# A change to a kernel

A Trainium2 kernel in raw Bass. Each change is traced through the code before it is run; then its result is given, and at the end why.

## The inputs

From the reference program:

~~~python
D_MODEL = 1024
BATCH = 1
SEQ = 512
DEPTH = 1
CHUNK = 64
HEAD_DIM = 64
SWA_Q_HEADS = 8
SWA_KV_HEADS = 2
SWA_WINDOW = 128
WINDOW_CHUNKS = SWA_WINDOW // CHUNK
SWA_BLOCK = 128
FOX_HEADS = 4
SB_HEADS = 4
ATTN_BLOCK = 128
MIX_HEADS = SWA_Q_HEADS + FOX_HEADS + SB_HEADS
MIX_WIDTH = MIX_HEADS * HEAD_DIM
A_Q = SWA_Q_HEADS * HEAD_DIM
A_KV = SWA_KV_HEADS * HEAD_DIM
B_W = FOX_HEADS * HEAD_DIM
C_W = SB_HEADS * HEAD_DIM
IN_SPLITS = (A_Q, A_KV, A_KV, B_W, B_W, B_W, FOX_HEADS, C_W, C_W, C_W)
IN_WIDTH = A_Q + 2 * A_KV + 3 * B_W + FOX_HEADS + 3 * C_W
N_EXPERTS = 32
TOP_K = 4
D_EXPERT = D_MODEL
SWIGLU_LIMIT = 7.0
SWIGLU_ALPHA = 1.702
EXPERT_BLOCK = 256
EPS = 1e-5
kernel_name = "hybrid_chunk_causal_swa_fox_stickbreak_moe"
_drawn_inputs = setup_inputs
def setup_inputs(seed: int = 0) -> dict:
    key = jax.random.key(seed)
    ks = jax.random.split(key, 20)
    nrm = lambda k, shape, s: jax.random.normal(k, shape, jnp.float32) * s
    d = D_MODEL
    return {
        "x": nrm(ks[0], (BATCH, SEQ, d), 1.0),
        "c": nrm(ks[1], (BATCH, d), 1.0),
        "norm1_gain": 1.0 + nrm(ks[2], (DEPTH, d), 0.05),
        "norm2_gain": 1.0 + nrm(ks[3], (DEPTH, d), 0.05),
        "ada_w": nrm(ks[4], (DEPTH, d, 6 * d), 0.5 * d ** -0.5),
        "ada_b": nrm(ks[5], (DEPTH, 6 * d), 0.02),
        "w_in": nrm(ks[6], (DEPTH, d, IN_WIDTH), d ** -0.5),
        "attn_sinks": nrm(ks[7], (DEPTH, SWA_Q_HEADS), 1.0),
        "forget_bias": 1.0 + nrm(ks[8], (DEPTH, FOX_HEADS), 0.5),
        "mix_out_gain": 1.0 + nrm(ks[9], (DEPTH, MIX_WIDTH), 0.05),
        "w_out": nrm(ks[10], (DEPTH, MIX_WIDTH, d), MIX_WIDTH ** -0.5),
        "router_w": nrm(ks[11], (DEPTH, d, N_EXPERTS), d ** -0.5),
        "router_b": nrm(ks[12], (DEPTH, N_EXPERTS), 0.01),
        "expert_w_gate_up": nrm(ks[13], (DEPTH, N_EXPERTS, d, 2 * D_EXPERT), d ** -0.5),
        "expert_b_gate_up": nrm(ks[14], (DEPTH, N_EXPERTS, 2 * D_EXPERT), 0.02),
        "expert_w_down": nrm(ks[15], (DEPTH, N_EXPERTS, D_EXPERT, d), D_EXPERT ** -0.5),
        "expert_b_down": nrm(ks[16], (DEPTH, N_EXPERTS, d), 0.02),
        "final_gain": 1.0 + nrm(ks[17], (d,), 0.05),
    }
def setup_inputs(seed=0):
    import zlib
    import numpy as np
    out = dict(_drawn_inputs(seed))
    spreads = {}
    factors = {'attn_sinks': 64.0,
     'mix_out_gain': 2.738,
     'router_b': 12.698,
     'expert_b_gate_up': 8.0,
     'expert_b_down': 21.518}
    for name, (base, spread) in spreads.items():
        noise = np.random.default_rng([zlib.crc32(name.encode()), seed]).standard_normal(out[name].shape)
        drawn = base * np.exp(spread * noise) if base else spread * noise
        out[name] = __import__('jax').numpy.asarray(drawn.astype(out[name].dtype))
    for name, factor in factors.items():
        out[name] = (out[name] * factor).astype(out[name].dtype)
    return out
~~~

## The kernel

This version passes the check below. Parts that the changes do not touch are left out, as marked.

~~~python
from contextlib import ExitStack
import concourse.bass as bass
from concourse import mybir
F32 = mybir.dt.float32
F32R = mybir.dt.float32r
I32 = mybir.dt.int32
U32 = mybir.dt.uint32
ALU = mybir.AluOpType
ACT = mybir.ActivationFunctionType
AX = mybir.AxisListType
P = 128
SEQ, D = 512, 1024
NT, NK = SEQ // P, D // P
HD = 64
CW = 512
SWA_Q, SWA_KV, FOX, SB = 8, 2, 4, 4
HEADS = SWA_Q + FOX + SB
NE, TOPK = 32, 4
# ... lines 19 to 21 left out
LIMIT, ALPHA, EPS = 7.0, 1.702, 1e-5
NEG = -1e30
QSCALE = HD ** -0.5
SLOTS = 6
KQ = 2
SPLITS = 8
GU_CHUNKS, DN_CHUNKS = 2 * D // CW, D // CW
CHUNKS = GU_CHUNKS + DN_CHUNKS
UPC = NK // KQ
UNITS = CHUNKS * UPC
POOL_Q = 1
USEMS = 8
# ... lines 34 to 38 left out
KB = 1024
def build_program(nc, x, c, norm1_gain, norm2_gain, ada_w, ada_b, w_in, attn_sinks, forget_bias,
                  mix_out_gain, w_out, router_w, router_b, w_gu, b_gu, w_dn, b_dn, final_gain, out):
    ctx = ExitStack()
    with ctx:
        base = (nc.sbuf_base + 31) // 32 * 32
        def at(name, shape, dt, offset):
            return nc.alloc_sbuf_tensor_at(name, shape, dt, offset=base + offset)
        ring = at("ring", [P, SLOTS, NK, CW], F32, 0)
        cursor = [96 * KB]
# ... lines 49 to 55 left out
        ident = small("ident", [P, P], F32)
# ... lines 57 to 69 left out
        my_slot = small("my_slot", [P, NT, TOPK], F32)
        my_slot_i = small("my_slot_i", [P, NT, TOPK], I32)
        gate = small("gate", [P, NT, TOPK], F32)
# ... lines 73 to 79 stand in the diff
        o = at("o", [P, NT, D], F32, R0)
        h2_row = at("h2_row", [P, NT, D], F32, R0)
        mod1 = at("mod1", [P, 2 * D], F32, R1)
        cumf_row = at("cumf_row", [P, FOX, SEQ], F32, R1)
        alibi = at("alibi", [P, 4, P], F32, R1 + 10 * KB)
        c_rep = at("c_rep", [P, NK, P], F32, R1 + 12 * KB)
        ada_acc = at("ada_acc", [P, 2, CW], F32, R1)
        stay_from = at("stay_from", [P, SEQ + 8], F32, R1 + 12 * KB)
        hT = at("hT", [P, NK, SEQ], F32, R2)
        oT = at("oT", [P, NK, SEQ], F32, R2)
        h2T = at("h2T", [P, NK, SEQ], F32, R2)
# ... lines 91 to 103 left out
        gain = at("gain", [P, D], F32, R4)
        h_row = at("h_row", [P, 2, D], F32, R4 + 4 * KB)
# ... lines 106 to 114 left out
        low_strict = at("low_strict", [P, P], F32, R4 + 18 * KB + 512)
        causal_add = at("causal_add", [P, P], F32, R4 + 19 * KB)
        tail = R4 + 20 * KB
        flog = at("flog", [P, NT, FOX], F32, tail)
        fwork = at("fwork", [P, NT, FOX], F32, tail + 64)
        fbias = at("fbias", [P, FOX], F32, tail + 128)
        cumf_col = at("cumf_col", [P, NT, FOX], F32, tail + 160)
        mrow = at("mrow", [P, 40, 4], F32, tail + 224)
        tail2 = R3 + 37 * KB + 544
        sinkd = at("sinkd", [P, 8, 4], F32, tail2)
        lrow = at("lrow", [P, 8, 4], F32, tail2 + 128)
# ... lines 126 to 135 stand in the diff
        top = at("top", [P, NT, 8], F32, R3 + 33 * KB + 640)
        topi = at("topi", [P, NT, 8], U32, R3 + 33 * KB + 768)
        topf = at("topf", [P, NT, TOPK], F32, R3 + 33 * KB + 896)
        hot = at("hot", [P, NT, TOPK, NE], F32, R3 + 34 * KB + 128)
# ... lines 140 to 142 left out
        rest = R2
        hot_w = at("hot_w", [P, NT, TOPK, NE], F32, rest)
# ... lines 145 to 156 left out
        def moe(name, shape, dt):
            size = 4
            for s in shape[1:]:
                size *= s
            t = at(name, shape, dt, m[0])
            m[0] += size
            return t
        w_hi = moe("w_hi", [P, SPLITS, KQ, CW], F32R)
        w_lo = moe("w_lo", [P, SPLITS, KQ, CW], F32R)
        aT_hi = moe("aT_hi", [P, NK, P], F32R)
        aT_lo = moe("aT_lo", [P, NK, P], F32R)
# ... lines 168 to 177 stand in the diff
        bgu_hi = moe("bgu_hi", [P, CW], F32R)
# ... lines 179 to 190 stand in the diff
        bank = [ctx.enter_context(nc.psum_tensor(f"bank{i}", [P, 512], F32)) for i in range(8)]
        y_dram = nc.dram_tensor("y_slots", [SEQ * TOPK + P, D], F32, kind="Internal").ap()
        h2_dram = nc.dram_tensor("h2_rows", [SEQ, D], F32, kind="Internal").ap()
        res_dram = nc.dram_tensor("residual", [NT, P, D], F32, kind="Internal").ap()
        mod_dram = nc.dram_tensor("mod_row_dram", [1, 4 * D], F32, kind="Internal").ap()
        def sem(name):
            return ctx.enter_context(nc.semaphore(name))
        ring_loaded = [sem(f"ring_loaded{i}") for i in range(SLOTS)]
        (consts, c_in, x_got, gain_got, mod1_bias, small_got, late_got, x_again, bdn_got, bgu_got) = (sem(n) for n in (
            "consts", "c_in", "x_got", "gain_got", "mod1_bias", "small_got", "late_got", "x_again", "bdn_got", "bgu_got"))
        dve_chain, act_chain = sem("dve_chain"), sem("act_chain")
        c_sig, c_ready = sem("c_sig"), sem("c_ready")
        ssq_ready, var_ready, std_ready = sem("ssq_ready"), sem("var_ready"), sem("std_ready")
        ada_done, ada_read = sem("ada_done"), sem("ada_read")
        h_ready, ht_done, ht_read = sem("h_ready"), sem("ht_done"), sem("ht_read")
        proj_done, proj_read = sem("proj_done"), sem("proj_read")
# ... lines 207 to 213 stand in the diff
        hss_ready, hstd_ready, o_norm, ot_done, ot_read = (sem(n) for n in ("hss_ready", "hstd_ready", "o_norm", "ot_done", "ot_read"))
        mix_done, mix_read, x2_ready = sem("mix_done"), sem("mix_read"), sem("x2_ready")
        h2_ready, h2t_done, h2t_read, h2_stored = (sem(n) for n in ("h2_ready", "h2t_done", "h2t_read", "h2_stored"))
        router_done, gate_z, gate_e, gates_ready, mask_ready, rank_done, tables_ready = (sem(n) for n in (
            "router_done", "gate_z", "gate_e", "gates_ready", "mask_ready", "rank_done", "tables_ready"))
        bdn_ready = sem("bdn_ready")
        gt_done, gt_read, gb_done, gb_read, resid_ready, res_stored, bgu_ready = (sem(n) for n in (
            "gt_done", "gt_read", "gb_done", "gb_read", "resid_ready", "res_stored", "bgu_ready"))
        split_hi = [sem(f"split_hi{i}") for i in range(USEMS)]
        split_lo = [sem(f"split_lo{i}") for i in range(USEMS)]
        unit_used = [sem(f"unit_used{i}") for i in range(USEMS)]
        pick_step, pick_ready, pick_e_ready = sem("pick_step"), sem("pick_ready"), sem("pick_e_ready")
        ids_done, ids_ready, x_rows_got, xt_done, xt_hi_ready, xt_lo_ready = (sem(n) for n in (
            "ids_done", "ids_ready", "x_rows_got", "xt_done", "xt_hi_ready", "xt_lo_ready"))
        glu_ready = sem("glu_ready")
        lin_ready = [sem(f"lin_ready{i}") for i in range(GU_CHUNKS)]
        sig_ready = sem("sig_ready")
        prod_ready = sem("prod_ready")
        act_ready = [sem(f"act_ready{i}") for i in range(GU_CHUNKS)]
        at_done = [sem(f"at_done{i}") for i in range(GU_CHUNKS)]
        at_hi_ready = [sem(f"at_hi_ready{i}") for i in range(GU_CHUNKS)]
        at_lo_ready = [sem(f"at_lo_ready{i}") for i in range(GU_CHUNKS)]
        y_ready = [sem(f"y_ready{i}") for i in range(DN_CHUNKS)]
        y_stored = sem("y_stored")
        experts_over = sem("experts_over")
        fin_got, acc_step, fin_ss, fin_var, fin_std, fin_ready = (sem(n) for n in (
            "fin_got", "acc_step", "fin_ss", "fin_var", "fin_std", "fin_ready"))
        y_got = [sem(f"y_got{i}") for i in range(NT)]
        out_stored = [sem(f"out_stored{i}") for i in range(2)]
# ... lines 243 to 271 left out
        proj_chunk, ada2_chunk = [], []
# ... lines 273 to 292 left out
        def slot_at(g):
            return g % RING0
# ... lines 295 to 312 left out
        ATT = [("swa", ch, 0) for ch in range(SEQ // HD)]
# ... lines 314 to 317 left out
        NU = len(ATT)
# ... lines 319 to 358 left out
        def _(pool):
# ... lines 360 to 389 left out
            for m in range(len(ada2_chunk)):
# ... lines 391 to 396 left out
                pool.dma_start(mod_row[:, m % 2], ada_b[:, (4 + m) * CW:(5 + m) * CW]).then_inc(bias_got[m % 2], 16)
            for m in range(len(ada2_chunk) - 2, len(ada2_chunk)):
                pool.wait_ge(row_ready, m + 1)
                pool.dma_start(mod_dram[:, m * CW:(m + 1) * CW], mod_row[:, m % 2]).then_inc(row_stored, 16)
# ... lines 401 to 408 left out
            def split_low(j):
                ch, q = divmod(j, UPC)
                g.tensor_tensor(w_lo[:, j % SPLITS], ring[:, slot_of(ch), KQ * q:KQ * q + KQ, :],
                                w_hi[:, j % SPLITS].bitcast(F32), ALU.subtract).then_inc(split_lo[j % USEMS], 1)
# ... lines 413 to 416 left out
            for ch in range(LEAD):
                pool.wait_ge(split_hi[ch * UPC + POOL_Q], 1)
                split_low(ch * UPC + POOL_Q)
            n_passes = pool.value_load(passes_i[0:1, 0:1], min_val=NE, max_val=MAX_PASSES)
            with pool.Fori(0, n_passes) as p:
                p1, p2 = pool.snap(p + 1), pool.snap(p + 2)
                nth = [pool.snap(p * GU_CHUNKS + (ch + 1)) for ch in range(GU_CHUNKS)]
                turn = turns(pool, p)
                for step in range(1, CHUNKS + 1):
# ... lines 426 to 439 stand in the diff
                    pool.wait_ge(split_hi[j % USEMS], turn[j // USEMS])
                    split_low(j % UNITS)
            pool.wait_ge(experts_over, 1)
            for n in range(NT):
                for k in range(TOPK):
                    g.indirect_dma_start(
                        out=ring[:, n].rearrange("p a b -> p (a b)")[:, k * D:(k + 1) * D], out_offset=None,
                        in_=y_dram[0:SEQ * TOPK, :], in_offset=bass.IndirectOffsetOnAxis(ap=my_slot_i[:, n, k:k + 1], axis=0),
                        bounds_check=SEQ * TOPK - 1, oob_is_err=True).then_inc(y_got[n], 16)
        @block.scalar
        def _(sc):
            a = nc.scalar
            chain = [0]
            def link(ins):
                chain[0] += 1
                ins.then_inc(act_chain, 1)
# ... lines 456 to 467 stand in the diff
            for n in range(NT):
                if n >= 1:
                    sc.wait_ge(ssq_ready, n)
                a.activation(h_row[:, 0], x_in[:, n], ACT.Square, accum_out=ssq[:, n:n + 1]).then_inc(ssq_ready, 1)
            sc.wait_ge(var_ready, 1)
            a.activation(rstd[:, 0:4], ssq[:, 4:8], ACT.Sqrt).then_inc(std_ready, 1)
            for n in range(NT):
# ... lines 475 to 481 stand in the diff
                link(a.activation(fwork[:], fwork[:], ACT.Exp, scale=-1.0))
                a.activation(fwork[:], fwork[:], ACT.Ln, bias=1.0).then_inc(fl_ready, 1)
            def transposed(u):
                kind, n, _ = ATT[u]
                rows = HD if (kind, n) == ("swa", 0) else P
                cols = SEQ if kind == "swa" else (n + 1) * P
                sc.wait_ge(pt_done, u + 1)
                if u >= AB:
                    sc.wait_ge(pv_done, u - AB + 1)
                a.copy(probT[0:rows, u % AB, 0:cols], pt_bank(u)[0:rows, 0:cols]).then_inc(pt_read, 1)
            def outputs(u):
                kind, n, h = ATT[u]
                if kind == "swa" and n % 2 == 1:
                    sc.wait_ge(pv_done, u + 1)
                    a.copy(o[:, n // 2, 0:512], bank[4 + (n // 2) % 2][:]).then_inc(o_read_a, 1)
                if kind == "sb" and h == SB - 1:
                    sc.wait_ge(pv_done, u + 1)
                    a.copy(o[:, n, 768:1024], bank[4 + n % 2][:, 0:256]).then_inc(o_read_a, 1)
# ... lines 500 to 552 left out
            for n in range(NT):
# ... lines 554 to 556 left out
                a.activation(osq[:], resid[:, n], ACT.Square, accum_out=ssq[:, n:n + 1]).then_inc(ssq_ready, 1)
# ... lines 558 to 563 left out
            a.activation(gate[:], gate[:], ACT.Exp).then_inc(gate_e, 1)
            a.activation(warm[:], ident[:, 0:8], ACT.Sigmoid)
            def split_high(j):
                ch, q = divmod(j, UPC)
                a.copy(w_hi[:, j % SPLITS], ring[:, slot_of(ch), KQ * q:KQ * q + KQ, :]).then_inc(split_hi[j % USEMS], 1)
            def tokens_high(value):
                sc.wait_ge(xt_done, value)
                a.copy(xT_hi[:, 0:4], bank[6][:].rearrange("p (k t) -> p k t", k=4))
                a.copy(xT_hi[:, 4:8], bank[7][:].rearrange("p (k t) -> p k t", k=4)).then_inc(xt_hi_ready, 1)
            def act_high(ch, p1, p2):
# ... lines 574 to 582 stand in the diff
            for j in range(UPC):
                split_high(j)
            tokens_high(1)
# ... lines 586 to 591 stand in the diff
            n_passes = sc.value_load(passes_i[0:1, 0:1], min_val=NE, max_val=MAX_PASSES)
            with sc.Fori(0, n_passes) as p:
# ... lines 594 to 600 stand in the diff
                    if ch <= GU_CHUNKS:
                        sc.wait_ge(glu_ready, nth[ch - 1])
                        a.activation(sig[:, (ch - 1) % 2], glu[:, (ch - 1) % 2], ACT.Sigmoid,
                                     scale=ALPHA).then_inc(sig_ready, 1)
                    sc.wait_ge(ring_loaded[slot_of(cc)], loaded[load0[cc] + (ch + LEAD - 1) // CHUNKS])
                    for q in range(UPC):
                        j = (ch + LEAD - 1) * UPC + q
                        sc.wait_ge(unit_used[j % USEMS], turn[j // USEMS])
                        split_high(cc * UPC + q)
                        if ch <= GU_CHUNKS and q == 1:
# ... lines 611 to 623 stand in the diff
                    sc.wait_ge(y_ready[hf], p2)
                sc.dma_start(y_at, y_row[:]).then_inc(y_stored, 16)
            stored = sc.snap(n_passes * 16 + 16)
            split_past = sc.snap(n_passes * UTURNS + 1)
            for j in range(USEMS):
                sc.wait_ge(split_lo[j], split_past)
# ... lines 630 to 639 stand in the diff
                sc.wait_ge(fin_var, n + 1)
                a.activation(rstd[:, n:n + 1], ssq[:, 4 + n:5 + n], ACT.Sqrt).then_inc(fin_std, 1)
                sc.wait_ge(fin_ready, n + 1)
# ... lines 643 to 646 left out
        def _(ve):
            v = nc.vector
            chain = [0]
            def link(ins):
                chain[0] += 1
                ins.then_inc(dve_chain, 1)
                ve.wait_ge(dve_chain, chain[0])
# ... lines 654 to 657 left out
            v.tensor_copy(c_rep[:], wide(c_col[:, 2, :], NK, P)).then_inc(c_ready, 1)
# ... lines 659 to 667 left out
            v.tensor_scalar(ssq[:, 4:8], ssq[:, 0:4], 1.0 / D, EPS, ALU.mult, ALU.add).then_inc(var_ready, 1)
            ve.wait_ge(std_ready, 1)
            link(v.reciprocal(rstd[:, 0:4], rstd[:, 0:4]))
            ve.wait_ge(mod1_bias, 16)
# ... lines 672 to 678 stand in the diff
            for n in range(NT):
                if n >= 2:
                    ve.wait_ge(ht_done, 2 * (n - 1))
                link(v.scalar_tensor_tensor(h_row[:, n % 2], x_in[:, n], rstd[:, n:n + 1], mod1[:, D:2 * D], ALU.mult, ALU.mult))
                v.tensor_tensor(h_row[:, n % 2], h_row[:, n % 2], mod1[:, 0:D], ALU.add).then_inc(h_ready, 1)
            link(v.memset(stay_from[:], 1.0))
            ve.wait_ge(ht_done, 2 * NT)
            def ada_step(m, k):
                g, acc_m = ada2_chunk[m], ada_acc[:, m % 2]
                w = ring[:, slot_at(g), k, :]
                if k == 0:
                    ve.wait_ge(ring_loaded[slot_at(g)], ring_value[g])
# ... lines 691 to 703 left out
            def project(j):
# ... lines 705 to 728 left out
                if j == GATE_JOBS - 1:
                    ve.wait_ge(proj_read, j + 1)
                    v.tensor_tensor(flog[:], flog[:], fbias[:].unsqueeze(1).broadcast_to([P, NT, FOX]), ALU.add).then_inc(fz_ready, 1)
# ... lines 732 to 751 left out
            def fox_outputs(u):
                kind, n, h = ATT[u]
                if kind == "fox" and h == FOX - 1:
                    ve.wait_ge(pv_done, u + 1)
                    link(v.reciprocal(lfox[:, n, :], lfox[:, n, :]))
# ... lines 757 to 762 stand in the diff
                if kind == "swa":
                    first = HD if n == 0 else 0
                    s4 = score[:, b].rearrange("p (t j) -> p t j", t=4)[:, :, first:]
# ... lines 766 to 769 left out
                    link(v.tensor_reduce(mtmp[:], s4, AX.X, ALU.max))
# ... lines 771 to 784 left out
                else:
# ... lines 786 to 788 left out
                    link(v.tensor_tensor_scan(stay_from[:, 0:cols][:, ::-1], soft[:, b, 0:cols][:, ::-1],
                                              ones[:, 0:1].broadcast_to([P, cols]), 1.0, ALU.mult, ALU.mult))
# ... lines 791 to 793 left out
                if kind == "swa":
                    swa_normalize(u)
                for j in JOBS_OF.get(u - 1, ()):
# ... lines 797 to 813 stand in the diff
                on = o[:, n].rearrange("p (h d) -> p h d", h=HEADS)
                v.tensor_tensor(on, on, wide(hss[:, n, :], HEADS, HD), ALU.mult).then_inc(o_norm, 1)
            ve.wait_ge(late_got, 80)
            gate1, shift2, scale2, gate2 = (mod2[:, i * D:(i + 1) * D] for i in range(4))
            link(v.scalar_tensor_tensor(scale2, scale2, 1.0, gain2[:], ALU.add, ALU.mult))
# ... lines 819 to 825 left out
            for n in range(NT):
# ... lines 827 to 837 left out
                v.tensor_scalar(ssq[:, 4 + n:5 + n], ssq[:, n:n + 1], 1.0 / D, EPS, ALU.mult, ALU.add).then_inc(var_ready, 1)
# ... lines 839 to 913 left out
            def split_low(j):
                ch, q = divmod(j, UPC)
                v.tensor_tensor(w_lo[:, j % SPLITS], ring[:, slot_of(ch), KQ * q:KQ * q + KQ, :],
                                w_hi[:, j % SPLITS].bitcast(F32), ALU.subtract).then_inc(split_lo[j % USEMS], 1)
# ... lines 918 to 927 left out
                                ALU.subtract).then_inc(at_lo_ready[ch], 1)
            n_passes = ve.value_load(passes_i[0:1, 0:1], min_val=NE, max_val=MAX_PASSES)
            ve.sem_inc(lin_ready[2], 1)
# ... lines 931 to 936 stand in the diff
                ve.sem_inc(at_lo_ready[ch], 1)
            v.tensor_scalar(pick_e[:], expert_of_row[:], 0.0, None, ALU.is_equal).then_inc(pick_e_ready, 1)
            tokens_low(1)
            for j in range(LEAD * UPC):
# ... lines 941 to 949 stand in the diff
                v.tensor_scalar(pass_slots[:], slot_iota[:], ybase[:, bass.ds(p1, 1)], None, ALU.add).then_inc(pick_step, 1)
                ve.wait_ge(pick_step, p1)
                make_pick(dest[:, :, bass.ds(e_next, 1)])
                for ch in range(1, CHUNKS + 1):
                    cc = (ch + LEAD - 1) % CHUNKS
                    if ch <= GU_CHUNKS:
                        c0, used = ch - 1, ch * UPC - 1
                        gu = bank[c0 % 2][:].rearrange("p (f two) -> p f two", two=2)
                        ve.wait_ge(unit_used[used % USEMS], turn[used // USEMS + 1])
                        ve.wait_ge(act_ready[(c0 + 2) % 4], p1)
                        v.tensor_scalar(glu[:, c0 % 2], gu[:, :, 0], LIMIT, None, ALU.min).then_inc(glu_ready, 1)
                        v.tensor_scalar(lin[:, c0 % 2], gu[:, :, 1], 1.0 - LIMIT, 1.0 + LIMIT, ALU.max, ALU.min).then_inc(lin_ready[c0], 1)
                    for q in range(UPC):
                        j = (ch + LEAD - 1) * UPC + q
                        if q != POOL_Q:
                            ve.wait_ge(split_hi[j % USEMS], turn[j // USEMS])
                            split_low(cc * UPC + q)
                        if ch <= GU_CHUNKS and q == 1:
                            act_low(ch - 1, p1)
                        if ch == GU_CHUNKS + 1 and q == 1:
# ... lines 970 to 992 stand in the diff
                link(v.reciprocal(rstd[:, n:n + 1], rstd[:, n:n + 1]))
                v.scalar_tensor_tensor(cur, cur, rstd[:, n:n + 1], gain_f[:], ALU.mult, ALU.mult).then_inc(fin_ready, 1)
        @block.tensor
        def _(pe):
            t = nc.tensor
# ... lines 998 to 1010 stand in the diff
                for half in range(2):
                    if n >= 2:
# ... lines 1013 to 1019 stand in the diff
                pe.wait_ge(acc_ready, m + 1)
                if m >= 1:
                    pe.wait_ge(row_ready, m)
                t.matmul(bank[3][0:1, :], ones[:, 0:1], ada_acc[:, m % 2], start=True, stop=True).then_inc(sum_done, 1)
            def project(j):
# ... lines 1025 to 1028 left out
                if kind == "cum_col":
                    pe.wait_ge(lf_ready, 1)
                    for n in range(NT):
                        for m in range(n + 1):
                            mm = t.matmul(dstb[:, n * FOX:(n + 1) * FOX], ones[:] if m < n else tri_incl[:, 0:P], flog[:, m, :],
                                          start=(m == 0), stop=(m == n))
                elif kind == "cum_row":
                    pe.wait_ge(lfb_ready, cols + 1)
                    for m in range(NT):
                        mm = t.matmul(dstb[:, m * P:SEQ], lfb[:, cols % 2, m, :], tri_incl[:, 0:SEQ - m * P],
                                      start=(m == 0), stop=(m == NT - 1))
                else:
                    g = proj_chunk[i]
                    pe.wait_ge(ring_loaded[slot_at(g)], ring_value[g])
                    w = ring[:, slot_at(g)]
                    if kind == "V":
                        c0, c1, tokens = cols
                        for m, t0 in enumerate(tokens):
                            for k in range(NK):
                                mm = t.matmul(dstb[:, m * (c1 - c0):(m + 1) * (c1 - c0)], hT[:, k, t0:t0 + P], w[:, k, c0:c1],
                                              start=(k == 0), stop=(k == NK - 1))
                    else:
                        for k in range(NK):
                            mm = t.matmul(dstb[:], w[:, k, cols:cols + P], hT[:, k, :], start=(k == 0), stop=(k == NK - 1))
# ... lines 1053 to 1057 left out
            def scores(u):
# ... lines 1059 to 1067 left out
                if kind == "swa":
                    k0 = 0 if n == 0 else (n - 1) * HD
                    for tt in range(4):
                        for a in range(2):
                            half = slice(HD * a, HD * a + HD)
                            first = HD if n == 0 else 0
                            mm = t.matmul(dst[half, tt * P + first:(tt + 1) * P], qaT[half, tt, n * HD:(n + 1) * HD],
                                          kaT[half, k0:(n + 1) * HD], start=True, stop=True)
                else:
                    q, kk = (qfT, kfT) if kind == "fox" else (qsT, ksT)
                    half = slice(HD * (h % 2), HD * (h % 2) + HD)
                    mm = t.matmul(dst[:, 0:(n + 1) * P], q[half, h // 2, n * P:(n + 1) * P], kk[half, h // 2, 0:(n + 1) * P],
                                  start=True, stop=True)
                mm.then_inc(score_done, 1)
            def transpose_probs(u):
# ... lines 1083 to 1096 left out
                if kind == "swa" and n == 0:
                    for tt in range(4):
                        mm = t.transpose(dst[0:HD, tt * P:(tt + 1) * P], prob[:, b, tt * P + HD:(tt + 1) * P], ident[:])
                else:
                    for m in range(4 if kind == "swa" else n + 1):
                        mm = t.transpose(dst[:, m * P:(m + 1) * P], prob[:, b, m * P:(m + 1) * P], ident[:])
                mm.then_inc(pt_done, 1)
            def times_values(u):
# ... lines 1105 to 1107 left out
                if kind == "swa":
# ... lines 1109 to 1111 left out
                    rows = HD if n == 0 else P
                    vals = va[:, n // 2] if n % 2 else (va[0:HD, 0] if n == 0 else va_mid[:, n // 2 - 1])
                    q0 = (n % 2) * HD
                    for tt in range(4):
                        for a in range(2):
                            head = tt + 4 * a
                            mm = t.matmul(dst[q0:q0 + HD, head * HD:(head + 1) * HD],
                                          probT[0:rows, b, tt * P + a * HD:tt * P + (a + 1) * HD],
                                          vals[0:rows, a * HD:(a + 1) * HD], start=True, stop=True)
                else:
# ... lines 1122 to 1130 left out
                    for m in range(n + 1):
                        mm = t.matmul(dst[:, h * HD:(h + 1) * HD], probT[:, b, m * P:(m + 1) * P], vals[:, m, h * HD:(h + 1) * HD],
# ... lines 1133 to 1147 left out
            for n in range(NT):
                pe.wait_ge(o_norm, n + 1)
                for half in range(2):
                    if n >= 2:
                        pe.wait_ge(ot_read, 2 * (n - 2) + half + 1)
                    for k in range(4):
                        kk = 4 * half + k
                        mm = t.transpose(bank[4 + 2 * (n % 2) + half][:, k * P:(k + 1) * P], o[:, n, kk * P:(kk + 1) * P], ident[:])
                    mm.then_inc(ot_done, 1)
            def h2_transposed(n):
                pe.wait_ge(h2_ready, n + 1)
                for half in range(2):
                    if n >= 2:
                        pe.wait_ge(h2t_read, 2 * (n - 2) + half + 1)
                    for k in range(4):
                        kk = 4 * half + k
                        mm = t.transpose(bank[4 + 2 * (n % 2) + half][:, k * P:(k + 1) * P], h2_row[:, n, kk * P:(kk + 1) * P], ident[:])
                    mm.then_inc(h2t_done, 1)
            def router(n):
# ... lines 1167 to 1169 left out
                for k in range(NK):
                    mm = t.matmul(bank[0][:, n * NE:(n + 1) * NE], h2T[:, k, n * P:(n + 1) * P], rw[:, k, :],
# ... lines 1172 to 1174 left out
            for n in range(NT):
                pe.wait_ge(ot_read, 2 * n + 2 if n < NT - 1 else 2 * NT)
                for half in range(2):
# ... lines 1178 to 1181 left out
                    for k in range(NK):
                        mm = t.matmul(bank[i % 4][:], oT[:, k, n * P:(n + 1) * P], ring[:, slot_at(g), k, :],
# ... lines 1184 to 1197 left out
            for n in range(NT):
                mm = t.matmul(bank[2][:, 0:NE], ones[:], mask[:, n, :], start=(n == 0), stop=(n == NT - 1))
            mm.then_inc(rank_done, 1)
            pe.wait_ge(gates_ready, 1)
            for n in range(NT):
                mm = t.transpose(bank[3][0:NE, n * P:(n + 1) * P], gates_e[:, n, :], ident[:])
            mm.then_inc(gt_done, 1)
            def token_numbers():
                for n in range(NT):
                    mm = t.matmul(bank[7][:, 0:1], pick[:, n, :], tok_id[:, n:n + 1], start=(n == 0), stop=(n == NT - 1))
                mm.then_inc(ids_done, 1)
            def transpose_tokens():
                for k in range(NK):
                    mm = t.transpose(bank[6 + k // 4][:, (k % 4) * P:(k % 4 + 1) * P], x_rows[:, k * P:(k + 1) * P], ident[:])
# ... lines 1212 to 1301 left out
~~~

## The check

Each version is built for the chip and then run in the instruction-level simulator with its race detector on. The run must end, and the outputs must be finite and agree with the reference within bounds. A version can fail by a data race, a semaphore race, a deadlock, NaN or inf, wrong values, a read of memory that it has not written, or a refusal by the build. The simulator fills memory that was never written with NaN and refuses most reads of bytes that still belong to an earlier tile.

## Change 1, to the kernel above

~~~diff
--- before.py
+++ after.py
@@ -73,7 +73,7 @@
         ssq = small("ssq", [P, 8], F32)
         rstd = small("rstd", [P, 8], F32)
         neg_sink = small("neg_sink", [P, 4], F32)
-        assert cursor[0] <= 101 * KB, cursor[0]
+        assert cursor[0] + 512 <= 101 * KB, cursor[0]
         R0 = 101 * KB
         R1, R2, R3, R4 = R0 + 16 * KB, R0 + 32 * KB, R0 + 48 * KB, R0 + 86 * KB
         x_in = at("x_in", [P, NT, D], F32, R0)
@@ -126,10 +126,10 @@
         lfox = at("lfox", [P, NT, FOX], F32, tail2 + 256)
         mtmp = at("mtmp", [P, 4], F32, tail2 + 320)
         c_col = at("c_col", [P, 4, NK], F32, tail2 + 352)
-        assert base + tail + 224 + 640 <= nc.sbuf_usable_end
-        osq = at("osq", [P, D], F32, R4)
-        hss = at("hss", [P, NT, HEADS], F32, R4 + 4 * KB)
-        gain2 = at("gain2", [P, D], F32, R4 + 12 * KB + 512)
+        assert base + tail + 864 <= nc.sbuf_usable_end
+        osq = at("osq", [P, D], F32, R4 + 12 * KB)
+        hss = at("hss", [P, NT, HEADS], F32, R4 + 19 * KB + 512)
+        gain2 = at("gain2", [P, D], F32, R4 + 8 * KB)
         rw = at("rw", [P, NK, NE], F32, R3 + 32 * KB)
         rb = at("rb", [P, NE], F32, R3 + 33 * KB)
         logit = at("logit", [P, NT, NE], F32, R3 + 33 * KB + 128)
@@ -168,10 +168,9 @@
         glu = moe("glu", [P, 2, CW // 2], F32)
         lin = moe("lin", [P, 2, CW // 2], F32)
         sig = moe("sig", [P, 2, CW // 2], F32)
-        prod = moe("prod", [P, 2, CW // 2], F32)
         act_out = moe("act_out", [P, 2, CW // 2], F32)
         y_row = moe("y_row", [P, D], F32)
-        assert m[0] == R4, (m[0], R4)
+        gate2_row = moe("gate2_row", [P, D], F32)
         x_rows = moe("x_rows", [P, D], F32)
         xT_hi = moe("xT_hi", [P, NK, P], F32R)
         xT_lo = moe("xT_lo", [P, NK, P], F32R)
@@ -179,12 +178,11 @@
         bgu_lo = moe("bgu_lo", [P, CW], F32R)
         pick = moe("pick", [P, NT, P], F32)
         ids = moe("ids", [P, 8], I32)
-        pass_slots = moe("pass_slots", [P, P], F32)
+        pass_slots = at("pass_slots", [P, P], F32, R0 - 512)
         pick_e = moe("pick_e", [P, P], F32R)
         assert base + m[0] <= nc.sbuf_usable_end, (base + m[0], nc.sbuf_usable_end)
         y_tok = ring
         res_f = at("res_f", [P, NT, D], F32, R2)
-        gate2_f = at("gate2_f", [P, D], F32, R2 + 16 * KB)
         gain_f = at("gain_f", [P, D], F32, R2 + 20 * KB)
         acc = at("acc", [P, 2, D], F32, R2 + 24 * KB)
         junk_f = at("junk_f", [P, D], F32, R2 + 32 * KB)
@@ -207,7 +205,7 @@
         fz_ready, fl_ready, lfb_ready = sem("fz_ready"), sem("fl_ready"), sem("lfb_ready")
         score_done, score_read, max_ready, exp_ready, swa_ready, tri_ready, sb_read, stick_ready = (sem(n) for n in (
             "score_done", "score_read", "max_ready", "exp_ready", "swa_ready", "tri_ready", "sb_read", "stick_ready"))
-        lf_ready = sem("lf_ready")
+        lf_ready, gate2_got = sem("lf_ready"), sem("gate2_got")
         acc_ready, sum_done, row_ready, row_stored = (sem(n) for n in ("acc_ready", "sum_done", "row_ready", "row_stored"))
         bias_got = [sem(f"bias_got{i}") for i in range(2)]
         pt_done, pt_read, pv_done, o_read_a, o_read_v = (sem(n) for n in ("pt_done", "pt_read", "pv_done", "o_read_a", "o_read_v"))
@@ -426,14 +424,14 @@
                     ch = step - 1
                     if ch < GU_CHUNKS:
                         pool.wait_ge(lin_ready[ch], p2 if ch >= 2 else p1)
-                        g.tensor_tensor(prod[:, ch % 2], glu[:, ch % 2], lin[:, ch % 2], ALU.mult).then_inc(prod_ready, 1)
+                        g.tensor_tensor(lin[:, ch % 2], glu[:, ch % 2], lin[:, ch % 2], ALU.mult).then_inc(prod_ready, 1)
                         pool.wait_ge(prod_ready, nth[ch])
                         pool.wait_ge(sig_ready, nth[ch])
                         pool.wait_ge(at_done[(ch + 2) % 4], p1)
                         if ch == 1:
                             pool.wait_ge(xt_done, p1)
                             pool.wait_ge(ids_ready, p2)
-                        g.tensor_tensor(act_out[:, ch % 2], prod[:, ch % 2], sig[:, ch % 2], ALU.mult).then_inc(act_ready[ch], 1)
+                        g.tensor_tensor(act_out[:, ch % 2], lin[:, ch % 2], sig[:, ch % 2], ALU.mult).then_inc(act_ready[ch], 1)
                         if ch == 1:
                             fetch_tokens()
                     j = (step + LEAD - 1) * UPC + POOL_Q
@@ -456,12 +454,12 @@
                 sc.wait_ge(act_chain, chain[0])
             sc.dma_start(c_col[:, 0, :], c.rearrange("a (k p) -> p (a k)", p=P), allow_slow_non_contiguous=True).then_inc(c_in, 16)
             xv = x[0].rearrange("(n p) d -> p n d", p=P)
-            sc.dma_start(x_in[:], xv).then_inc(x_got, 16)
-            sc.dma_start(gain[:], norm1_gain.broadcast_to([P, D])).then_inc(gain_got, 16)
-            sc.dma_start(mod1[:], ada_b[:, 0:2 * D].broadcast_to([P, 2 * D])).then_inc(mod1_bias, 16)
             sc.dma_start(neg_sink[0:64, :], attn_sinks[:, 0:4].broadcast_to([64, 4])).then_inc(small_got, 16)
             sc.dma_start(neg_sink[64:128, :], attn_sinks[:, 4:8].broadcast_to([64, 4])).then_inc(small_got, 16)
             sc.dma_start(fbias[:], forget_bias.broadcast_to([P, FOX])).then_inc(small_got, 16)
+            sc.dma_start(x_in[:], xv).then_inc(x_got, 16)
+            sc.dma_start(mod1[:], ada_b[:, 0:2 * D].broadcast_to([P, 2 * D])).then_inc(mod1_bias, 16)
+            sc.dma_start(gain[:], norm1_gain.broadcast_to([P, D])).then_inc(gain_got, 16)
             sc.wait_ge(c_in, 16)
             a.activation(c_col[:, 1, :], c_col[:, 0, :], ACT.Sigmoid).then_inc(c_sig, 1)
             sc.wait_ge(x_got, 16)
@@ -475,7 +473,7 @@
                 for half in range(2):
                     sc.wait_ge(ht_done, 2 * n + half + 1)
                     a.copy(hT[:, 4 * half:4 * half + 4, n * P:(n + 1) * P],
-                           bank[2 + 2 * (n % 2) + half][:].rearrange("p (k t) -> p k t", k=4)).then_inc(ht_read, 1)
+                           bank[4 + 2 * (n % 2) + half][:].rearrange("p (k t) -> p k t", k=4)).then_inc(ht_read, 1)
             def softplus():
                 sc.wait_ge(fz_ready, 1)
                 link(a.activation(fwork[:], flog[:], ACT.Abs))
@@ -574,9 +572,6 @@
                 sc.wait_ge(at_done[ch], p2 if ch >= 2 else p1)
                 half = bank[4 + ch % 2][:, 0:256].rearrange("p (k t) -> p k t", k=2)
                 a.copy(aT_hi[:, 2 * ch:2 * ch + 2], half).then_inc(at_hi_ready[ch], 1)
-            sc.sem_inc(y_stored, 16)
-            for hf in range(DN_CHUNKS):
-                sc.sem_inc(y_ready[hf], 1)
             sc.wait_ge(h2_stored, 16 * NT)
             sc.wait_ge(router_done, 1)
             sc.wait_ge(ring_loaded[slot_of(0)], 16 * load0[0])
@@ -586,6 +581,7 @@
             sc.wait_ge(resid_ready, 2 * NT)
             sc.wait_ge(bgu_ready, 1)
             sc.dma_start(res_dram.rearrange("n p d -> p n d"), resid[:]).then_inc(res_stored, 16)
+            sc.dma_start(gate2_row[:], mod_dram[:, 3 * D:4 * D].broadcast_to([P, D])).then_inc(gate2_got, 16)
             sc.wait_ge(ring_loaded[slot_of(1)], 16 * load0[1])
             for j in range(UPC, LEAD * UPC):
                 split_high(j)
@@ -594,7 +590,6 @@
                 p1, p2 = sc.snap(p + 1), sc.snap(p + 2)
                 nth = [sc.snap(p * GU_CHUNKS + (ch + 1)) for ch in range(GU_CHUNKS)]
                 turn = turns(sc, p)
-                stored = sc.snap(p * 16 + 16)
                 loaded = {v: sc.snap(p * 16 + 16 * v) for v in sorted(set(load0[LEAD:]) | {v + 1 for v in load0[:LEAD]})}
                 for ch in range(1, CHUNKS + 1):
                     cc = (ch + LEAD - 1) % CHUNKS
@@ -611,13 +606,6 @@
                             act_high(ch - 1, p1, p2)
                         if ch == GU_CHUNKS + 1 and q == 1:
                             tokens_high(p2)
-                    if ch == GU_CHUNKS + 1:
-                        sc.wait_ge(y_stored, stored)
-                    if ch > GU_CHUNKS:
-                        hf = ch - GU_CHUNKS - 1
-                        used = ch * UPC - 1
-                        sc.wait_ge(unit_used[used % USEMS], turn[used // USEMS + 1])
-                        a.copy(y_row[:, hf * CW:(hf + 1) * CW], bank[2 + hf][:]).then_inc(y_ready[hf], 1)
                 first_slot = sc.value_load(ybase_i[0:1, bass.ds(p, 1)], min_val=0, max_val=SEQ * TOPK)
                 y_at = y_dram[bass.ds(first_slot, P), :]
                 for hf in range(DN_CHUNKS):
@@ -630,10 +618,9 @@
             sc.wait_ge(y_stored, stored)
             sc.sem_inc(experts_over, 1)
             sc.dma_start(res_f[:], res_dram.rearrange("n p d -> p n d")).then_inc(fin_got, 16)
-            sc.dma_start(gate2_f[:], mod_dram[:, 3 * D:4 * D].broadcast_to([P, D])).then_inc(fin_got, 16)
             sc.dma_start(gain_f[:], final_gain.rearrange("(a d) -> a d", a=1).broadcast_to([P, D])).then_inc(fin_got, 16)
             for n in range(NT):
-                sc.wait_ge(acc_step, 6 * n + 6)
+                sc.wait_ge(acc_step, TOPK * (n + 1))
                 if n >= 1:
                     sc.wait_ge(fin_ss, n)
                 a.activation(junk_f[:], acc[:, n % 2], ACT.Square, accum_out=ssq[:, n:n + 1]).then_inc(fin_ss, 1)
@@ -672,7 +659,7 @@
             for i in range(4):
                 ve.wait_ge(ada_done, i + 1)
                 m = mod1[:, i * CW:(i + 1) * CW]
-                v.tensor_tensor(m, bank[i % 2][:], m, ALU.add).then_inc(ada_read, 1)
+                v.tensor_tensor(m, bank[i][:], m, ALU.add).then_inc(ada_read, 1)
             ve.wait_ge(gain_got, 16)
             ve.wait_ge(ada_read, 4)
             link(v.scalar_tensor_tensor(mod1[:, D:2 * D], mod1[:, D:2 * D], 1.0, gain[:], ALU.add, ALU.mult))
@@ -757,6 +744,11 @@
                     v.tensor_tensor(o[:, n, 512:768].rearrange("p (h d) -> p h d", h=FOX),
                                     bank[4 + n % 2][:, 0:256].rearrange("p (h d) -> p h d", h=FOX),
                                     wide(lfox[:, n, :], FOX, HD), ALU.mult).then_inc(o_read_v, 1)
+                    ve.wait_ge(o_read_a, NT + n + 1)
+                    ve.wait_ge(o_read_v, n + 1)
+                    link(v.tensor_tensor(osq[:], o[:, n], o[:, n], ALU.mult))
+                    link(v.tensor_reduce(hss[:, n, :], osq[:].rearrange("p (h d) -> p h d", h=HEADS), AX.X, ALU.add))
+                    v.tensor_scalar(hss[:, n, :], hss[:, n, :], 1.0 / HD, EPS, ALU.mult, ALU.add).then_inc(hss_ready, 1)
             for u, (kind, n, h) in enumerate(ATT):
                 b, cols = u % AB, (n + 1) * P
                 diag = slice(n * P, (n + 1) * P)
@@ -797,17 +789,11 @@
                     project(j)
                 if u == FOX0 - 1:
                     ve.wait_ge(proj_read, len(PROJ))
+                    ve.wait_ge(row_stored, 16 * len(ada2_chunk))
                 if u >= 3:
                     fox_outputs(u - 3)
             for u in range(NU - 3, NU):
                 fox_outputs(u)
-            ve.wait_ge(pv_done, NU)
-            for n in range(NT):
-                ve.wait_ge(o_read_a, NT + n + 1)
-                ve.wait_ge(o_read_v, NT)
-                link(v.tensor_tensor(osq[:], o[:, n], o[:, n], ALU.mult))
-                link(v.tensor_reduce(hss[:, n, :], osq[:].rearrange("p (h d) -> p h d", h=HEADS), AX.X, ALU.add))
-                v.tensor_scalar(hss[:, n, :], hss[:, n, :], 1.0 / HD, EPS, ALU.mult, ALU.add).then_inc(hss_ready, 1)
             ve.wait_ge(hstd_ready, 1)
             link(v.reciprocal(hss[:].rearrange("p n h -> p (n h)"), hss[:].rearrange("p n h -> p (n h)")))
             for n in range(NT):
@@ -931,6 +917,9 @@
             ve.sem_inc(lin_ready[3], 1)
             ve.sem_inc(act_ready[2], 1)
             ve.sem_inc(act_ready[3], 1)
+            ve.sem_inc(y_stored, 16)
+            for hf in range(DN_CHUNKS):
+                ve.sem_inc(y_ready[hf], 1)
             for i in range(USEMS):
                 ve.sem_inc(unit_used[i], 1)
             for ch in (2, 3):
@@ -941,9 +930,11 @@
                 if j % UPC != POOL_Q:
                     ve.wait_ge(split_hi[j], 1)
                     split_low(j)
+            ve.wait_ge(gate2_got, 16)
             ve.wait_ge(res_stored, 16)
             with ve.Fori(0, n_passes) as p:
                 p1, p2 = ve.snap(p + 1), ve.snap(p + 2)
+                stored = ve.snap(p * 16 + 16)
                 turn = turns(ve, p)
                 e_next = ve.value_load(etab_i[0:1, bass.ds(p1, 1)], min_val=0, max_val=NE - 1)
                 ve.wait_ge(ids_done, p1)
@@ -970,23 +961,28 @@
                             tokens_low(p2)
                     if ch == 1:
                         token_ids(p2)
+                    if ch == GU_CHUNKS + 1:
+                        ve.wait_ge(y_stored, stored)
+                    if ch > GU_CHUNKS:
+                        hf = ch - GU_CHUNKS - 1
+                        used = ch * UPC - 1
+                        ve.wait_ge(unit_used[used % USEMS], turn[used // USEMS + 1])
+                        v.tensor_tensor(y_row[:, hf * CW:(hf + 1) * CW], bank[2 + hf][:], gate2_row[:, hf * CW:(hf + 1) * CW],
+                                        ALU.mult).then_inc(y_ready[hf], 1)
                     if ch == GU_CHUNKS:
                         v.tensor_scalar(pick_e[:], expert_of_row[:], etab[:, bass.ds(p1, 1)], None, ALU.is_equal).then_inc(pick_e_ready, 1)
-            ve.wait_ge(fin_got, 48)
+            ve.wait_ge(fin_got, 32)
             for n in range(NT):
                 rows = ring[:, n].rearrange("p a b -> p (a b)")
                 cur = acc[:, n % 2]
                 if n >= 2:
                     ve.wait_ge(out_stored[n % 2], 16 * (n // 2))
                 ve.wait_ge(y_got[n], 16 * TOPK)
-                v.tensor_scalar(cur, rows[:, 0:D], gate[:, n, 0:1], None, ALU.mult).then_inc(acc_step, 1)
-                for k in range(1, TOPK):
-                    ve.wait_ge(acc_step, 6 * n + k)
-                    v.scalar_tensor_tensor(cur, rows[:, k * D:(k + 1) * D], gate[:, n, k:k + 1], cur, ALU.mult, ALU.add).then_inc(acc_step, 1)
-                ve.wait_ge(acc_step, 6 * n + 4)
-                v.tensor_tensor(cur, cur, gate2_f[:], ALU.mult).then_inc(acc_step, 1)
-                ve.wait_ge(acc_step, 6 * n + 5)
-                v.tensor_tensor(cur, cur, res_f[:, n], ALU.add).then_inc(acc_step, 1)
+                for k in range(TOPK):
+                    if k:
+                        ve.wait_ge(acc_step, TOPK * n + k)
+                    v.scalar_tensor_tensor(cur, rows[:, k * D:(k + 1) * D], gate[:, n, k:k + 1], cur if k else res_f[:, n],
+                                           ALU.mult, ALU.add).then_inc(acc_step, 1)
                 ve.wait_ge(fin_ss, n + 1)
                 v.tensor_scalar(ssq[:, 4 + n:5 + n], ssq[:, n:n + 1], 1.0 / D, EPS, ALU.mult, ALU.add).then_inc(fin_var, 1)
                 ve.wait_ge(fin_std, n + 1)
@@ -998,13 +994,11 @@
             def ada(g, i):
                 pe.wait_ge(ring_loaded[slot_at(g)], ring_value[g])
                 for k in range(NK):
-                    mm = t.matmul(bank[i % 2][:], c_rep[:, k, :], ring[:, slot_at(g), k, :], start=(k == 0), stop=(k == NK - 1))
+                    mm = t.matmul(bank[i][:], c_rep[:, k, :], ring[:, slot_at(g), k, :], start=(k == 0), stop=(k == NK - 1))
                 mm.then_inc(ada_done, 1)
             pe.wait_ge(consts, N_CONST)
             pe.wait_ge(c_ready, 1)
             for i in range(4):
-                if i >= 2:
-                    pe.wait_ge(ada_read, i - 1)
                 ada(i, i)
             for n in range(NT):
                 pe.wait_ge(h_ready, n + 1)
@@ -1013,7 +1007,7 @@
                         pe.wait_ge(ht_read, 2 * (n - 2) + half + 1)
                     for k in range(4):
                         kk = 4 * half + k
-                        mm = t.transpose(bank[2 + 2 * (n % 2) + half][:, k * P:(k + 1) * P], h_row[:, n % 2, kk * P:(kk + 1) * P], ident[:])
+                        mm = t.transpose(bank[4 + 2 * (n % 2) + half][:, k * P:(k + 1) * P], h_row[:, n % 2, kk * P:(kk + 1) * P], ident[:])
                     mm.then_inc(ht_done, 1)
             pe.wait_ge(ht_read, 2 * NT)
             def ada_sum(m):
~~~

### Trace

**Step 1. Inventory, in diff order.**
- Space assert: 512 bytes reserved under R0.
- osq moves to R4+12K, hss to R4+19.5K, gain2 to R4+8K. The tail assert is reworded.
- MoE area: `prod` removed, `gate2_row` added, `pass_slots` placed at R0-512, `gate2_f` removed.
- New semaphore `gate2_got`.
- Pool: the product is written in place in `lin`.
- Scalar: start-up DMAs reordered; hT copies read banks 4..7; y_ready/y_stored seeds, the y copy and its waits removed; gate2_row DMA added; final waits renumbered.
- Vector: mod1 reads bank[i]; head norms move into `fox_outputs`; `row_stored` wait added; seeds, y multiply by gate2 and a shorter final sum added.
- PE: ada uses banks 0..3 with no `ada_read` wait; h transposes use banks 4..7.

**Step 2. Space, in bytes.**
The visible MoE tiles up to the old assert are 32K+32K+4K+4K+2K×5+4K = 86K, which is R4-R0, so they start at R0. New layout relative to R0: aT 64-72K, glu 72-74K, lin 74-76K, sig 76-78K, act_out 78-80K, y_row 80-84K, gate2_row 84-88K, x_rows 88-92K, xT_hi 92-96K, xT_lo 96-100K, bgu 100-104K, pick 104-106K, ids 32 bytes, pick_e 512 bytes. The end is R0+106K+544. R0 is 101K, so this is 207K+544 = 212512. The tail assert needs R4+20K+864 = 207K+864 = 212832, and the passing code already met that (224+640 = 864). The new end is lower. `cursor[0] + 512 <= 101 * KB` depends on hidden small tiles; that total cannot be formed.

**Step 3. Do osq, hss and gain2 fall on live bytes?**
low_strict covers R4+18.5K..19K and causal_add 19K..19.5K. hss is 4·16·4 = 256 bytes, from 19.5K to 19.75K, below tail at 20K. osq is 12K..16K and gain2 8K..12K, so they are disjoint. h_row (4K..12K) is finished once the transposes are done. Hidden lines place other names in R4 and hold the gain2 load's wait. For osq, whose writes now come during attention, the new `ve.wait_ge(row_stored, 16 * len(ada2_chunk))` and the existing `proj_read` wait fence the mod-row and projection work. Complete clearance of gain2 cannot be read from printed lines.

**Step 4. Can the moved head norm deadlock?**
`fox_outputs(u)` for h = 3 waits `o_read_a >= NT+n+1`, at n=0: 5, at n=3: 8. The increments are four from odd swa units, then one per sb n. A single `FOX0` fence and a tail loop of `fox_outputs` over the last three units indicate fox units stand last, so the sb outputs were issued long before. The ATT lines are hidden. `o_read_v >= n+1` is met by the multiply just issued.
The row_stored wait needs 8 stores, 128. Pool issues the last two after `row_ready` 7 and 8. Whether every ada step precedes FOX0-1 is in hidden lines; all projections must already be read there. No printed line places ada work later.
The multiply and the reduce each go through `link`, so osq and hss are waited on before the next Vector instruction reads them. The removed `pv_done, NU` wait is repeated by `fox_outputs(NU-1)`, which waits for u+1 = NU.

**Step 5. Start-up banks.**
PE writes banks 0,1,2,3 once each, so no reuse wait is needed. Vector reads bank[i] after `ada_done >= i+1`. h transposes use 4,5 for n=0, 6,7 for n=1, and n=2 waits `ht_read` 1 and 2 for banks 4,5. Scalar copies from the same expression. Bank 3 is next used by `ada_sum`, after `ht_read 2*NT`; that follows h_ready, which follows Vector's `ada_read` 4. Both bank sets are ordered.

**Step 6. In-place `lin`.**
Pool writes lin[ch%2], waits `prod_ready nth[ch]`, then reads it for act_out. That is the completion wait Pool needs. Vector rewrites lin slot 0 at c0=0 after `act_ready[2] >= p+1` (seed 1 plus p passes), and at c0=2 after `act_ready[0] >= p+1`. Both follow Pool's last read. No other printed line reads the raw lin value.

**Step 7. y copy on Vector.**
At ch=5, used=19, semaphore 3, turn[3]; at ch=6, used=23, semaphore 7, turn[3]: the same formulas as on Scalar. By ch=5 Vector has already issued act_low for all four chunks and the splits for chunk 5-1 and beyond, so PE can finish unit 19. Operands are one PSUM input and one SBUF input, with SBUF output, which is legal for Vector.
`y_stored`: the seed is 16, pass 0 waits 16, pass 1 waits 32, the last n·16. Could pass 0's DMA meet the first wait? It is issued only after `y_ready[hf] >= 2`, which follows that wait. Scalar's end-of-pass `y_ready >= p2` is 1 + (p+1), met only after Vector's multiply. The full 16 stands for landed data, so y_row reuse is safe. Scalar's final `stored` is still defined after the loop. PE's bank 2/3 reuse waits are hidden, and the y_ready counts are unchanged.

**Step 8. Who writes gate2_row, and over what?**
The Scalar DMA follows `resid_ready 2*NT` and `bgu_ready`. The source mod_dram row was stored under row_stored, waited by Vector before resid work. Destination R0+84..88K overlaps the last 128 bytes of hot (82K+128..84K+128), sinkd/lrow/lfox/c_col near 85.5K, and the start of R4. Attention scalars are finished. Is hot still read? It belongs to routing and rank work, and gates are transposed before the bias product that feeds resid_ready; the exact reads are hidden.
Vector waits `gate2_got 16` before the loop, so the multiply sees landed data.
act_out (78-80K) may cover resid bytes; Pool writes it only after lin_ready, which follows Vector's `res_stored` wait.

**Step 9. The other shifted tiles.**
pick now spans R4+18K..20K, over low_strict and causal_add. low_strict and causal_add serve the attention, and pick needs dest, which needs the rank product. pick_e and ids cover flog..mrow, all attention data. xT_lo and bgu_hi overlap osq, whose last visible use is the second norm, ahead of routing. The staging place of bgu is hidden.

**Step 10. Final sum.**
fin_got has two DMAs, 32. For n: k=0 adds res_f, then k waits 4n+k; the last value is 4n+4, matching Scalar. The value is res + Σ gate·(y·gate2), algebraically equal to the earlier one. acc slot reuse keeps the `out_stored` wait.

**Step 11. Weighing.**
No printed line gives a certain fault. The riskiest new accesses are osq during attention, closed by the row_stored and proj_read waits, and gate2_row over routing scratch, closed by `resid_ready`. What remains is hidden placement in R4 (a race) and the small-tile assert. The forecast is a pass.

Verdict before the run: it passes the check (chance of passing: 82 in 100).

### Result

The version passed the check.

## Why change 1 passed

A near version failed with a data race:

~~~text
RaceCondition: Single-core race (core 0)
WRITE(osq_117) without proper synchronization with prior op READ(mod_row_97) that updates row_stored to 112, but this WRITE only waited on row_stored >= 96. The prior op is SDMA packets on SWDGE queue 0 (qPoolDynamic) engines 0,1,2,3,4,5,6,7,8,9,10,11,12,13,14,15 (#14 on engine 0).
Prior Instruction I-404 :  PL DMACopy wait:S[row_ready]>=7 out=[dt.float32@mod_row_dram_set+3072:[[32, 16], [1, 1], [1, 32]]] in=[dt.float32@mod_row_97_set:[[1024, 1], [32, 16], [1, 32]]] queue=qPoolDynamic mode=Copy oob_is_err=True cce_op=AluOpType.bypass single_packet=False ant_dge_precooked=False  update:S[row_stored]+=16
[cut]
~~~

From that version to this one:

~~~diff
--- before.py
+++ after.py
@@ -790,4 +790,5 @@
                 if u == FOX0 - 1:
                     ve.wait_ge(proj_read, len(PROJ))
+                    ve.wait_ge(row_stored, 16 * len(ada2_chunk))
                 if u >= 3:
                     fox_outputs(u - 3)
~~~

The easiest place to break is the new write of `osq` inside `fox_outputs`, at `link(v.tensor_tensor(osq[:], o[:, n], o[:, n], ALU.mult))`. `osq` now starts at `R4 + 12 * KB`. The message shows that it shares bytes with `mod_row`, whose placement is left out.

Pool stores `mod_row` to `mod_dram` in eight DMAs (4·1024/512), each adding 16 to `row_stored`. The last two, m = 6 and m = 7, are issued after `row_ready` 7 and 8 and bring the count to 112 and 128.

The near version lacked only `ve.wait_ge(row_stored, 16 * len(ada2_chunk))`. Its message names the m = 6 store: it waits on `row_ready` 7, writes from element 3072 = 6·512 and brings `row_stored` to 112. The `osq` write had waited only for 96, six stores, so that DMA could still be reading `mod_row`.

The added line waits for 128. It stands at `u == FOX0 - 1`, and `fox_outputs` writes `osq` only for a fox unit with `h == FOX - 1`, which comes later. The rule comes from the message: a compute write over bytes that a DMA reads must be ordered after that DMA's completion, here by the wait for the full count of `row_stored`, 128. The Trainium skill's DMA page (DMA: Bandwidth & Descriptors) likewise takes only the full increment as completion.

On a chip. No chip run of this version is shown, and a pass in the simulator leaves that open.

The trace in hindsight. The forecast was right. Step 3 decided it, naming the `row_stored` wait as the fence for `osq`. Step 4 counted it to 128 and found the last two stores behind `row_ready` 7 and 8. 

Steps 3, 4, 8 and 9 rested partly on left-out lines: other names in R4, the order of `ATT`, the place of the `ada_step` calls, the last reads of `hot` and the bgu staging. Step 2 could not form the total for the 512 bytes reserved under R0. The pass settles these for the build and the simulator: the asserts hold, no wait hangs and no race is reported. The near version's message also supplies the overlap of `osq` with `mod_row` that step 3 did not state.

To carry over. When a scratch tile is moved and its first write is brought forward, check which DMAs still read the bytes under it, and that the writing engine has waited for the count of the last such DMA, not one reached two stores earlier.
